# A change to a kernel

A Trainium2 kernel in raw Bass. Each change is traced through the code before it is run; then its result is given, and at the end why.

## The inputs

From the reference program:

~~~python
D_MODEL = 2048
BATCH = 1
SEQ = 256
DEPTH = 1
DEC_BATCH = 1
DEC_SEQ = 256
PAST_LEN = 128
RET_HEADS = 8
RET_DK = 128
RET_DV = 128
RET_QK = RET_HEADS * RET_DK
RET_WIDTH = RET_HEADS * RET_DV
CHUNK = 128
DIFF_HEADS = 8
DIFF_DQK = 64
DIFF_DV = 128
DIFF_QK = DIFF_HEADS * 2 * DIFF_DQK
DIFF_WIDTH = DIFF_HEADS * DIFF_DV
Q_BLOCK = 128
MIX_WIDTH = RET_WIDTH + DIFF_WIDTH
P_IN = 2 * RET_QK + 2 * RET_WIDTH + 2 * DIFF_QK + DIFF_WIDTH
PEER_HEADS = 8
PEER_NKEYS = 128
PEER_N = PEER_NKEYS * PEER_NKEYS
PEER_QDIM = 256
PEER_TOPK = 16
TOKEN_BLOCK = 128
EPS = 1e-6
kernel_name = "hybrid_retention_diffattn_peer_encoder"
_drawn_inputs = setup_inputs
def setup_inputs(seed: int = 0) -> dict:
    key = jax.random.key(seed)
    ks = jax.random.split(key, 32)
    f32 = jnp.float32
    nrm = lambda k, shape, s: jax.random.normal(k, shape, f32) * s
    base_logit = jnp.log(2.0 ** (5.0 + jnp.arange(RET_HEADS, dtype=f32)) - 1.0)
    return {
        "x_prompt": nrm(ks[0], (BATCH, SEQ, D_MODEL), 1.0),
        "x_sample": nrm(ks[1], (DEC_BATCH, DEC_SEQ, D_MODEL), 1.0),
        "c_prompt": nrm(ks[2], (BATCH, D_MODEL), 1.0),
        "c_sample": nrm(ks[3], (DEC_BATCH, D_MODEL), 1.0),
        "ada_w": nrm(ks[4], (DEPTH, D_MODEL, 6 * D_MODEL), 0.5 * D_MODEL ** -0.5),
        "ada_b": nrm(ks[5], (DEPTH, 6 * D_MODEL), 0.02),
        "mix_pre_w": 1.0 + nrm(ks[6], (DEPTH, D_MODEL), 0.02),
        "mix_post_w": 1.0 + nrm(ks[7], (DEPTH, D_MODEL), 0.02),
        "ffn_pre_w": 1.0 + nrm(ks[8], (DEPTH, D_MODEL), 0.02),
        "ffn_post_w": 1.0 + nrm(ks[9], (DEPTH, D_MODEL), 0.02),
        "w_in": nrm(ks[10], (DEPTH, D_MODEL, P_IN), D_MODEL ** -0.5),
        "w_out": nrm(ks[11], (DEPTH, MIX_WIDTH, D_MODEL), MIX_WIDTH ** -0.5),
        "ret_decay_fwd": base_logit[None] + nrm(ks[12], (DEPTH, RET_HEADS), 0.1),
        "ret_decay_bwd": base_logit[None] + nrm(ks[13], (DEPTH, RET_HEADS), 0.1),
        "ret_gn_w": 1.0 + nrm(ks[14], (DEPTH, RET_WIDTH), 0.02),
        "diff_lambda_q1": nrm(ks[15], (DEPTH, DIFF_DQK), 0.1),
        "diff_lambda_k1": nrm(ks[16], (DEPTH, DIFF_DQK), 0.1),
        "diff_lambda_q2": nrm(ks[17], (DEPTH, DIFF_DQK), 0.1),
        "diff_lambda_k2": nrm(ks[18], (DEPTH, DIFF_DQK), 0.1),
        "diff_subln_w": 1.0 + nrm(ks[19], (DEPTH, DIFF_DV), 0.02),
        "peer_w_query": nrm(ks[20], (DEPTH, D_MODEL, PEER_HEADS * PEER_QDIM), D_MODEL ** -0.5),
        "peer_sub_keys": nrm(ks[21], (DEPTH, PEER_HEADS, 2, PEER_NKEYS, PEER_QDIM // 2), (PEER_QDIM // 2) ** -0.5),
        "peer_u": nrm(ks[22], (DEPTH, PEER_N, D_MODEL), D_MODEL ** -0.5),
        "peer_v": nrm(ks[23], (DEPTH, PEER_N, D_MODEL), D_MODEL ** -0.5),
    }
def setup_inputs(seed=0):
    import zlib
    import numpy as np
    out = dict(_drawn_inputs(seed))
    spreads = {}
    factors = {'ffn_post_w': 8.0, 'ret_gn_w': 2.908}
    for name, (base, spread) in spreads.items():
        noise = np.random.default_rng([zlib.crc32(name.encode()), seed]).standard_normal(out[name].shape)
        drawn = base * np.exp(spread * noise) if base else spread * noise
        out[name] = __import__('jax').numpy.asarray(drawn.astype(out[name].dtype))
    for name, factor in factors.items():
        out[name] = (out[name] * factor).astype(out[name].dtype)
    return out
~~~

## The kernel

This version passes the check below. Parts that the changes do not touch are left out, as marked.

~~~python
import math
import numpy as np
P = 128
D = 2048
KD = D // P
SEQ = 256
GROUPS = 2
TPG = SEQ // P
NT = GROUPS * TPG
T = NT * P
HEADS = 8
DQK = 64
MODS = 6
NB = 512
ADA_BLOCKS = 2 * D // NB
LATE = (MODS - 2) * KD
PIECE = D // 2
PIECES = 2 * LATE // 8
WT = KD * P
WV = KD // 4 * 3 * P
EPS = 1e-6
LAM_INIT = 0.8 - 0.6 * math.exp(-0.3 * 0)
PEER_HEADS = 8
NKEYS = 128
TOPK = 16
SLOTS = PEER_HEADS * TOPK
WOC = 256
RSQRT_MAGIC = 0x5F3759DF
LOWEST = -3.0e38
GATHERED = 1
DT = NT - GATHERED
ND = DT * P
RING = 4
HALF = D // 2
PAIRS = NKEYS // 2
def build_program(nc, x, ct, c_rows, ada_w, ada_wt, ada_b, rows, w_t, w_v, w_o, w_q, keys_t, decay, lams, post1, pre2, post2,
# ... lines 37 to 41 left out
    ALU, ACT, AX = mybir.AluOpType, mybir.ActivationFunctionType, mybir.AxisListType.X
    ds = bass.ds
    with ExitStack() as ctx:
        def sbuf(name, shape, dtype=f32):
            return ctx.enter_context(nc.sbuf_tensor("sb_" + name, shape, dtype))
        def semaphore(name):
            return ctx.enter_context(nc.semaphore(name))
# ... lines 49 to 52 left out
        big_x, big_h, big_m, big_w = (arena[:, a:a + n] for a, n in zip((X0, H0, M0, W0), sizes))
        small = sbuf("small", [P, 11264])
        def placed(name, at, shape, dtype=f32):
            return nc.alloc_sbuf_tensor_at("sb_" + name, shape, dtype, offset=base + 4 * at)
        def rounded(name, at, shape):
            return placed(name, at, shape, f32r)
# ... lines 59 to 70 left out
        def carver(arena):
            at = [0]
            def take(n):
                at[0] += n
                assert at[0] <= arena.shape[1], at[0]
                return arena[:, at[0] - n:at[0]]
            return take
        take = carver(small)
        k_t, q_t, dk_t, dq_t = (take(T) for _ in range(4))
        vd = take(NT * 2 * P).rearrange("p (t m c) -> p t m c", t=NT, m=2)
# ... lines 81 to 84 left out
        decay_tab = take(384)
        ret_p = take(GROUPS * 512).rearrange("p (g s t) -> p g s t", g=GROUPS, s=TPG)
        soft = take(4 * 512).rearrange("p (u m k) -> p u m k", u=4, m=2)
        attn = take(4 * SEQ).rearrange("p (u k) -> p u k", u=4)
        attn_t = take(4 * SEQ).rearrange("p (u s q) -> p u s q", u=4, s=TPG)
        alibi = take(2 * SEQ).rearrange("p (t k) -> p t k", t=TPG)
        take = carver(small)
        keys_sb = take(2 * PEER_HEADS * NKEYS)
        qt_sb = take(2 * T).rearrange("p (m t) -> p m t", m=2)
# ... lines 94 to 96 left out
        slot_keys = take(2 * NT * SLOTS).rearrange("p (m t s) -> p m t s", m=2, t=NT)
        eidx = small[:, 8192:8704].bitcast(u32).rearrange("p (t s) -> p t s", t=NT)
        gates = small[:, 8704:9216].rearrange("p (t s) -> p t s", t=NT)
        mod_rows = small[0:GROUPS, 0:2 * NB].rearrange("g (r n) -> g r n", r=2)
        cols_in = small[:, 6 * NB + 256:6 * NB + 384]
        lam_in = small[:, 6 * NB:6 * NB + 4 * DQK].rearrange("p (v d) -> p v d", v=4)
        bias_rows = small[0:GROUPS, 3 * NB:5 * NB].rearrange("g (r n) -> g r n", r=2)
        ada_ring = [big_w[:, 0:8192], big_h]
        silu_r, silu_re = (small[0:GROUPS * KD, a:a + P] for a in (4096, 4096 + P))
        silu_b = big_x[:, 0:GROUPS * D].rearrange("p (g d) -> p g d", g=GROUPS)
        col_ring = big_x[:, GROUPS * D:GROUPS * D + 4 * PIECE].rearrange("p (r d) -> p r d", r=4)
        ada_ring = [a.rearrange("p (k n) -> p k n", k=KD) for a in ada_ring]
        mix_hi = rounded("mix_hi", X0, [P, KD, T])
        mix_lo = rounded("mix_lo", M0, [P, KD, T])
        post1_sb, pre2_sb = (small[:, i * D:(i + 1) * D] for i in (1, 2))
        coefs = [[big_w[:, i * D:(i + 1) * D] for i in (4, 5, 6)], [small[:, 3 * D:4 * D], small[:, 4 * D:5 * D], big_w[:, 0:D]]]
        wq_ring = [big_w[:, 4096:8192], big_w[:, 8192:12288]]
        wq_ring = [w.rearrange("p (k n) -> p k n", k=KD) for w in wq_ring]
        h2_t = placed("h2_t", M0, [P, KD, T])
        gather_ring = small[:, 0:RING * D].rearrange("p (r d) -> p r d", r=RING)
        by_slot = small[:, 0:3 * ND].rearrange("p (v n) -> p v n", v=3)
        hot = small[:, 2048:6144].rearrange("p (r v x k) -> p r v x k", r=4, v=2, x=4)
        table_sb = arena[:, H0 + D:H0 + D + NKEYS * P].rearrange("p (i n) -> p i n", i=NKEYS)
        at = H0 + D
        raw_ring = placed("raw_ring", at, [P, 2, D])
        at += 2 * D
        g_ring = arena[:, at:at + 2 * ND].rearrange("p (r n) -> p r n", r=2)
        gelu_sb = arena[:, at + 2 * ND:at + 4 * ND].rearrange("p (r n) -> p r n", r=2)
        w_ring = arena[:, at + 4 * ND:at + 6 * ND].rearrange("p (r n) -> p r n", r=2)
        at += 6 * ND
        raw_hi = rounded("raw_hi", at, [P, 2, D])
        raw_lo = rounded("raw_lo", at + 2 * D, [P, 2, D])
        at = W0 + D
        h2_hi = rounded("h2_hi", at, [P, KD, ND])
        h2_lo = rounded("h2_lo", at + KD * ND, [P, KD, ND])
        wraw_ring = placed("wraw_ring", at, [P, 2, 2, ND])
        w_hi = rounded("w_hi", at + 4 * ND, [P, 2, 2, ND])
        w_lo = rounded("w_lo", at + 8 * ND, [P, 2, 2, ND])
        y_dense = arena[:, at + 12 * ND:at + 12 * ND + DT * D].rearrange("p (t d) -> p t d", t=DT)
        acc = big_h[:, 0:D]
        gate2_sb, post2_sb, out_sb, out2_sb = (small[:, i * D:(i + 1) * D] for i in range(4))
        take = carver(tiny)
        ss_x = take(8)
        rstd_x = take(8)
        nt_a, nt_b, nt_y = take(8), take(8), take(8)
        silu_c = take(2 * KD)
        silu_e = take(2 * KD)
        lg_all = take(2 * HEADS)
        lg_t = [take(2 * HEADS) for _ in range(3)]
        lg_h = take(2)
        lam_dot = take(4)
        lam = take(2)
        bn6 = take(NT * 6).rearrange("p (t s) -> p t s", t=NT)
        mv = take(NT * 2).rearrange("p (t s) -> p t s", t=NT)
        nmax = take(4 * 2).rearrange("p (u m) -> p u m", u=4)
        esum = take(4 * 2).rearrange("p (u m) -> p u m", u=4)
        coef = take(4 * 2).rearrange("p (u m) -> p u m", u=4)
        iota = sbuf("iota", [P, NKEYS])
        iota16 = iota[:, 0:TOPK]
        stage = [take(RING).bitcast(u32) for _ in range(2)]
        hid = take(RING)
        ss_out = take(4)
        dif_ss = take(4)
        sub_w = take(1)
        hid_all = take(SLOTS)
        mod_cols = hid_all.rearrange("p (g c) -> p g c", g=GROUPS)
        mod_part = take(4 * 8).rearrange("p (s g c) -> p s g c", s=2, g=GROUPS)
        ret_out = sbuf("ret_out", [P, 8 * P])
        h_tmp = ret_out[:, :].rearrange("p (r t) -> p r t", r=2)
# ... lines 166 to 170 left out
        mod_bias, mod_late = tops[:, 0:P], tops[:, P:2 * P]
        take = carver(tops)
        top_v = take(2 * NT * TOPK).rearrange("p (m t k) -> p m t k", m=2, t=NT)
        top_i = take(2 * NT * TOPK).bitcast(u32).rearrange("p (m t k) -> p m t k", m=2, t=NT)
        top_if = take(2 * NT * TOPK).rearrange("p (m t k) -> p m t k", m=2, t=NT)
        best_v = take(NT * TOPK).rearrange("p (t k) -> p t k", t=NT)
        best_p = take(NT * TOPK).bitcast(u32).rearrange("p (t k) -> p t k", t=NT)
        part_u = take(NT * TOPK).bitcast(u32)
        part_f = take(NT * TOPK)
        pick = take(2 * NT * TOPK).rearrange("p (m t k) -> p m t k", m=2, t=NT)
        soft_e = take(NT * TOPK)
        pair_id = take(NT * TOPK).rearrange("p (t k) -> p t k", t=NT)
        psum = ctx.enter_context(nc.psum_tensor("ps_all", [P, 8 * NB], f32))
        def bank(i):
            return psum[:, i * NB:(i + 1) * NB]
        names = """consts rows_in x_in cols_in sumsq silu_e silu colsT cols_ev a1_cols lg_e lam_e lg_rdy
            silu_rows silu_out silu_in col_in0 col_in1 col_in2 col_in3 col_a col_used late_cols late_t late_row late_out bias_in
            ada_in0 ada_in1 ada_mm ada_row mod_out0 mod_out1 xs xtr h_tmp h_high h_low
            w_in0 w_in1 w_high w_low mix_out mix_in alibi_in proj proj_ev gate
            dlog dtab ret_s ret_pd ret_v ret_n dif_s dif_sd dif_m dif_e dif_c dif_t dif_te dif_v dif_sq dif_n out_t out_te
            mix_hi mix_lo wo_half wo_mm wo_act wo_dve coef_in gate1_in shift2_in coef o_sq x1 x1_sq h2 grp_done h2tr h2tr_ev
            wq_in0 wq_in1 key_in q_mm q_ev sc_mm sc_dve gl_in gl_exp eidx_rdy
            h2_hi h2_lo g_fin bs_t bs_ev g_ones g_hot g_mm g_ev g_out g_quarter0 g_quarter1 g_quarter2 g_quarter3 ru_in0 ru_in1 rg_in0 rg_in1 raw_hi raw_lo up_mm gelu w_rdy w_out0 w_out1
            h2_ps stage gr_in0 gr_in1 gr_in2 gr_in3 gr_used hid_rdy hid_gelu slot_w
            rv_in0 rv_in1 rw_in0 rw_in1 whi wlo down_mm down_ev acc_sq y y_out fin_in
            dve act spare""".split()
        S = {n: semaphore("s_" + n) for n in names}
        block = ctx.enter_context(nc.Block())
        def wait(eng, name, value):
            if not isinstance(value, int) or value > 0:
                eng.wait_ge(S[name], value)
        def wait_alone(eng, name, value):
            wait(eng, name, value)
            eng.sem_inc(S["spare"], 1)
        PRE1, GN, SUB = 4 * KD, 5 * KD, 5 * KD + HEADS
        MOD_ROWS = 2 * 2 * KD
        def groups_of(unit):
            return unit // TPG, unit % TPG
        @block.sync
        def _(sp):
            sp.dma_start(silu_c, ct).then_inc(S["consts"], 16)
            sp.dma_start(silu_r, c_rows).then_inc(S["consts"], 16)
            sp.dma_start(ident[:, :], ident_c).then_inc(S["consts"], 16)
            sp.dma_start(iota[:, :], iota_c).then_inc(S["consts"], 16)
            sp.dma_start(lg_all, decay.partition_broadcast(P)).then_inc(S["rows_in"], 16)
            sp.dma_start(lam_in, lams.partition_broadcast(P)).then_inc(S["rows_in"], 16)
            sp.dma_start(cols_in[MOD_ROWS:MOD_ROWS + KD + HEADS + 1, :], rows).then_inc(S["cols_in"], 16)
            def ada_load(n, r):
                sp.dma_start(ada_ring[r], ada_w[ds(n, 1)].rearrange("a p k n -> p (a k) n")).then_inc(S[f"ada_in{r}"], 16)
                sp.dma_start(bias_rows[:, r, :], ada_b[:, ds(n * NB, NB)].partition_broadcast(GROUPS)).then_inc(S[f"ada_in{r}"], 16)
            def mod_store(n, r):
                sp.wait_ge(S["ada_row"], n + 1)
                sp.dma_start(mod_d[:, ds(n * NB, NB)], mod_rows[:, r, :]).then_inc(S[f"mod_out{r}"], 16)
            for r in range(2):
                ada_load(r, r)
# ... lines 226 to 237 left out
            sp.wait_ge(S["silu_out"], 16)
            for g in range(GROUPS):
                sp.dma_start(cols_in[g * 2 * KD:(g + 1) * 2 * KD, :],
                             mod_d[g, 0:2 * D].rearrange("(r c) -> r c", c=P)).then_inc(S["cols_in"], 16)
            def piece_load(h, n):
                wait(sp, "w_low", 8 * h + n - 1)
                if n < 4:
                    sp.dma_start(w_raw[:, n % 2, :], w_t[ds(h, 1), n].rearrange("a p k c -> p (a k c)")).then_inc(S[f"w_in{n % 2}"], 16)
                else:
                    sp.dma_start(w_raw[:, n % 2, 0:WV], w_v[ds(h, 1), n - 4].rearrange("a p k c -> p (a k c)"))\
                        .then_inc(S[f"w_in{n % 2}"], 16)
            def col_load(h, n):
                if not (isinstance(h, int) and h == 0 and n < 4):
                    wait(sp, "col_used", h * PIECES + n - 3)
                sp.dma_start(col_ring[:, n % 4, :], ada_wt[ds(h, 1), n // 2, :, n % 2, :].rearrange("a p k -> p (a k)"))\
                    .then_inc(S[f"col_in{n % 4}"], 16)
            def mix_store(a):
                sp.wait_ge(S["out_te"], 2 * a + 2)
                for w in range(2):
                    sp.dma_start(mix_d[w, ds(a, 1)].rearrange("a p t -> p (a t)"), mix_out_sb[:, w, :]).then_inc(S["mix_out"], 16)
# ... lines 258 to 275 left out
            sp.wait_ge(S["xtr"], KD)
            for g in range(GROUPS):
                sp.dma_start(silu_b[:, g, :], silu_d[g:g + 1, :].partition_broadcast(P)).then_inc(S["silu_in"], 16)
            sp.wait_ge(S["silu_in"], 32)
            head_loads(0, first=True)
# ... lines 281 to 287 left out
            def wo_load(b, half):
                wait(sp, "w_low", 8 * HEADS + 2 * b + half - 1)
                sp.dma_start(w_raw[:, half, :], w_o[ds(b, 1), half].rearrange("a p k n -> p (a k n)")).then_inc(S[f"w_in{half}"], 16)
# ... lines 291 to 293 left out
            def coef_load(g, n):
                v = (2, 4, 3)[n]
                return sp.dma_start(coefs[g][n], mod_d[g:g + 1, v * D:(v + 1) * D].partition_broadcast(P))
            def mix_load(heads):
                sp.wait_ge(S["mix_out"], 32 * heads.stop)
                for w in range(2):
                    sp.dma_start(mix_t[:, w * HEADS + heads.start:w * HEADS + heads.stop, :], mix_d[w, heads].rearrange("a p t -> p a t"))\
                        .then_inc(S["mix_in"], 16)
            mix_load(slice(0, HEADS - 1))
            sp.wait_ge(S["col_used"], HEADS * PIECES)
            for g in range(GROUPS):
                sp.dma_start(mod_bias[g * LATE:(g + 1) * LATE, :], ada_b[0, 2 * D:MODS * D].rearrange("(c p) -> c p", p=P))\
                    .then_inc(S["bias_in"], 16)
            mix_store(HEADS - 1)
            mix_load(slice(HEADS - 1, HEADS))
            sp.wait_ge(S["late_row"], 1)
            for g in range(GROUPS):
                sp.dma_start(mod_d[g, 2 * D:MODS * D].rearrange("(c p) -> c p", p=P), mod_late[g * LATE:(g + 1) * LATE, :])\
                    .then_inc(S["late_out"], 16)
            sp.wait_ge(S["late_out"], 32)
            sp.wait_ge(S["out_te"], 2 * HEADS)
            sp.dma_start(post1_sb, post1.partition_broadcast(P)).then_inc(S["coef_in"], 16)
            sp.dma_start(pre2_sb, pre2.partition_broadcast(P)).then_inc(S["coef_in"], 16)
            for g, n in ((1, 0), (1, 1), (0, 2)):
                coef_load(g, n).then_inc(S["coef_in"], 16)
# ... lines 319 to 345 left out
            def u_load(n, r):
                wait(sp, "raw_lo", n - 1)
                sp.dma_start(raw_ring[:, r, :], u_t[ds(n, 1)].rearrange("a p d -> p (a d)")).then_inc(S[f"ru_in{r}"], 16)
            def g_load(n, r):
                wait(sp, "w_rdy", n + 1)
                sp.dma_start(g_ring[:, r, :], g_d[ds(n, 1)].rearrange("a p n -> p (a n)")).then_inc(S[f"rg_in{r}"], 16)
            def up_store(n, r):
                sp.wait_ge(S["w_rdy"], n + 3)
                sp.dma_start(w_d[ds(n, 1)].rearrange("a p n -> p (a n)"), w_ring[:, r, :]).then_inc(S[f"w_out{r}"], 16)
# ... lines 355 to 367 left out
            for r in range(2):
                g_load(NKEYS - 2 + r, r)
                up_store(NKEYS - 4 + r, r)
            for r in range(2):
                up_store(NKEYS - 2 + r, r)
            for r in range(2):
                sp.wait_ge(S[f"w_out{r}"], 16 * NKEYS // 2)
            def down_loads(half, m, r, n):
                wait(sp, "raw_lo", NKEYS + n - 1)
                v = v_tab[ds(m * 2 * P, 2 * P), ds(half * HALF, HALF)].rearrange("(e p) d -> p e d", e=2)
                sp.dma_start(raw_ring[:, r, :].rearrange("p (e d) -> p e d", e=2), v).then_inc(S[f"rv_in{r}"], 16)
                wait(sp, "wlo", n - 1)
                sp.dma_start(wraw_ring[:, r, :, :], w_d[ds(2 * m, 2)].rearrange("e p n -> p e n")).then_inc(S[f"rw_in{r}"], 16)
            sp.wait_ge(S["up_mm"], NKEYS)
            for r in range(2):
                down_loads(0, r, r, r)
            with sp.Fori(1, PAIRS // 2) as i:
                for r in range(2):
                    down_loads(0, 2 * i + r, r, 2 * i + r)
            with sp.Fori(0, PAIRS // 2) as i:
                for r in range(2):
                    down_loads(1, 2 * i + r, r, PAIRS + 2 * i + r)
            sp.wait_ge(S["gr_used"], 2 * SLOTS + RING)
            sp.dma_start(post2_sb, post2.partition_broadcast(P)).then_inc(S["fin_in"], 16)
            for t in range(NT):
                g = t // TPG
                if t % TPG == 0:
                    wait(sp, "y", t)
                    sp.dma_start(gate2_sb, mod_d[g:g + 1, 5 * D:6 * D].partition_broadcast(P)).then_inc(S["fin_in"], 16)
                sp.wait_ge(S["y"], t + 1)
                sp.dma_start(out[t * P:(t + 1) * P, :], out2_sb if t % 2 else out_sb).then_inc(S["y_out"], 16)
            sp.wait_ge(S["y_out"], 16 * NT)
        @block.tensor
        def _(pe):
            mm = nc.tensor.matmul
            def ada_block(i, r):
                n = i * 2 + r
                wait(pe, f"ada_in{r}", 32 * (i + 1))
                wait(pe, "ada_row", n - 1)
                for k in range(KD):
                    last = mm(bank(r)[0:GROUPS, :], silu_c[:, k * GROUPS:(k + 1) * GROUPS], ada_ring[r][:, k, :],
                              start=k == 0, stop=k == KD - 1)
                last.then_inc(S["ada_mm"], 1)
            pe.wait_ge(S["silu"], 1)
            for r in range(2):
                ada_block(0, r)
            with pe.Fori(1, ADA_BLOCKS // 2) as i:
                for r in range(2):
                    ada_block(i, r)
            pe.wait_ge(S["consts"], 64)
            pe.wait_ge(S["cols_in"], 48)
            n_rows = MOD_ROWS + KD + HEADS + 1
            nc.tensor.transpose(bank(3)[:, 0:n_rows], cols_in[0:n_rows, :], ident[0:n_rows, 0:n_rows]).then_inc(S["colsT"], 1)
            pe.wait_ge(S["xs"], NT)
            for k in range(KD):
                wait(pe, "h_tmp", k - 3)
# ... lines 424 to 427 left out
            def split_products(b, parts, start, stop):
                (a_hi, a_lo), (b_hi, b_lo) = parts
                mm(b, a_hi, b_hi, start=start, stop=False)
                mm(b, a_hi, b_lo, start=False, stop=False)
                return mm(b, a_lo, b_hi, start=False, stop=stop)
            def project(h, n):
                wait(pe, "w_low", 8 * h + n + 1)
                r = n % 2
                if n < 4:
                    wait(pe, "gate", 4 * (h - 1) + n + 1)
                    for k in range(KD):
                        c = slice(k * P, (k + 1) * P)
                        last = split_products(bank(n), ((w_high[:, r, c], w_low[:, r, c]), (h_hi[:, k, :], h_lo[:, k, :])),
                                              k == 0, k == KD - 1)
                else:
                    for t in range(NT):
                        if n == 4:
# ... lines 445 to 451 left out
            def ret_scores(a, g):
                wait(pe, "proj_ev", 8 * a + 2)
                wait(pe, "out_te", 2 * (a - 1) + g + 1)
                for s in range(TPG):
                    last = mm(bank(4 + g)[:, s * SEQ:(s + 1) * SEQ], k_t[:, (g * TPG + s) * P:(g * TPG + s + 1) * P],
                              q_t[:, g * SEQ:(g + 1) * SEQ], start=True, stop=True)
                last.then_inc(S["ret_s"], 1)
            def dif_scores(a, u):
                g, m = groups_of(u)
                wait(pe, "proj_ev", 8 * a + 4)
                if u < 2:
                    wait(pe, "dif_n", 4 * (a - 1) + u + 3)
                else:
                    wait(pe, "ret_pd", 2 * a + u - 1)
                b = bank(6 + u if u < 2 else 2 + u)
                for t in range(g * TPG, (g + 1) * TPG):
                    last = mm(b[:, t % TPG * SEQ:(t % TPG + 1) * SEQ], dq_t[m * DQK:(m + 1) * DQK, t * P:(t + 1) * P],
                              dk_t[m * DQK:(m + 1) * DQK, g * SEQ:(g + 1) * SEQ], start=True, stop=True)
                last.then_inc(S["dif_s"], 1)
            def ret_values(a, g):
                wait(pe, "dif_sd", 4 * a + g + 1)
                wait(pe, "ret_pd", 2 * a + g + 1)
                wait(pe, "proj_ev", 8 * a + 6 + 2 * g)
                for tt in range(TPG):
                    for s in range(TPG):
                        last = mm(bank(6 + g)[:, tt * P:(tt + 1) * P], ret_p[:, g, s, tt * P:(tt + 1) * P],
                                  vd[:, g * TPG + s, 0, :], start=s == 0, stop=s == TPG - 1)
                last.then_inc(S["ret_v"], 1)
            def dif_transposes(a, u):
                wait(pe, "dif_c", 4 * a + u + 1)
                if u < 2:
                    wait(pe, "dif_sd", 4 * a + u + 3)
                else:
                    wait(pe, "dif_te", 4 * a + u - 1)
                for s in range(TPG):
                    last = nc.tensor.transpose(bank(4 + u % 2)[:, s * P:(s + 1) * P], attn[:, u, s * P:(s + 1) * P], ident[:, :])
                last.then_inc(S["dif_t"], 1)
            def dif_values(a, u):
                g, qt = groups_of(u)
                wait(pe, "dif_te", 4 * a + u + 1)
                if u < 2:
                    wait(pe, "ret_n", 2 * a + u + 1)
                else:
                    wait(pe, "dif_n", 4 * a + u - 1)
                for s in range(TPG):
                    last = mm(bank(6 + u % 2)[:, 0:P], attn_t[:, u, s, :], vd[:, g * TPG + s, 1, :],
                              start=s == 0, stop=s == TPG - 1)
                last.then_inc(S["dif_v"], 1)
            def out_transposes(a, w):
                wait(pe, "dif_te", 4 * a + 3 + w)
                if w == 0:
                    wait(pe, "ret_n", 2 * a + 2)
                else:
                    wait(pe, "dif_n", 4 * a + 4)
                src = diff_o if w else ret_o
                for t in range(NT):
                    last = nc.tensor.transpose(bank(4 + w)[:, t * P:(t + 1) * P], src[:, t, :], ident[:, :])
                last.then_inc(S["out_t"], 1)
            def head_step(h, a):
                def p(n):
                    if h is not None:
                        project(h, n)
                def step(f, *units):
                    if a is not None:
                        for u in units:
                            f(a, u)
# ... lines 518 to 560 left out
            with pe.Fori(1, D // WOC // 2) as i:
                for r in range(2):
                    wait(pe, "wo_dve" if r else "wo_act", NT * i)
                    wo_block(2 * i + r, r)
            pe.wait_ge(S["wo_act"], NT * D // WOC // 2)
# ... lines 566 to 621 left out
            def down_pair(n, r, first, final):
                wait(pe, "raw_lo", NKEYS + n + 1)
                wait(pe, "wlo", n + 1)
                for e in range(2):
                    start, stop = first and e == 0, final and e == 1
                    for t in range(DT):
                        toks = slice(t * P, (t + 1) * P)
                        hi, lo = w_hi[:, r, e, toks], w_lo[:, r, e, toks]
                        for w, vs in ((hi, raw_hi), (hi, raw_lo), (lo, raw_hi)):
                            for b in range(2):
                                cols_ = slice(e * HALF + b * NB, e * HALF + (b + 1) * NB)
                                last = mm(bank(2 * t + b), w, vs[:, r, cols_], start=start and w is hi and vs is raw_hi,
                                          stop=stop and w is lo)
                last.then_inc(S["down_mm"], 1)
            for half in range(2):
                if half:
                    pe.wait_ge(S["down_ev"], 2 * DT)
                for r in range(2):
                    down_pair(half * PAIRS + r, r, r == 0, False)
# ... lines 641 to 646 left out
        def _(act):
# ... lines 648 to 665 left out
            def split_high(h, n):
                wait(act, f"w_in{n % 2}", 16 * (4 * h + n // 2 + 1))
                wait(act, "proj", 8 * h + n - 1)
                w = WT if n < 4 else WV
                acti(w_high[:, n % 2, 0:w], w_raw[:, n % 2, 0:w], ACT.Copy).then_inc(S["w_high"], 1)
            def decay_exp(a):
                act.wait_ge(S["dlog"], a + 1)
                wait(act, "ret_pd", 2 * a)
                acti(decay_tab, decay_log, ACT.Exp).then_inc(S["dtab"], 1)
            def evacuate(h, n):
                wait(act, "proj", 8 * h + min(n + 1, 4) if n < 4 else 8 * h + 8)
                if n < 4:
                    wait(act, "ret_s" if n < 2 else "dif_s", 2 * h if n < 2 else 4 * h)
                    dst = (k_t, q_t, dk_t, dq_t)[n]
                    acti(dst, bank(n), ACT.Copy, scale=P ** -0.5 if n == 0 else 1.0).then_inc(S["proj_ev"], 1)
                else:
                    t = n - 4
# ... lines 683 to 689 left out
            def soft_exp(a, u):
                wait(act, "dif_m", 4 * a + u // TPG * TPG + 2)
                for m in range(2):
                    last = acti(soft[:, u, m, :], soft[:, u, m, :], ACT.Exp, scale=DQK ** -0.5, bias=nmax[:, u, m:m + 1],
                                accum_out=esum[:, u, m:m + 1])
                last.then_inc(S["dif_e"], 1)
            def attn_evacuate(a, u):
                wait(act, "dif_t", 4 * a + u + 1)
                wait(act, "dif_v", 4 * (a - 1) + u + 1)
                acti(attn_t[:, u, :, :], bank(4 + u % 2)[:, 0:SEQ].rearrange("p (s q) -> p s q", s=TPG), ACT.Copy)\
                    .then_inc(S["dif_te"], 1)
            def dif_square(a, u):
                wait(act, "dif_v", 4 * a + u + 1)
                acti(soft[:, u, 0, 0:P], bank(6 + u % 2)[:, 0:P], ACT.Square, accum_out=dif_ss[:, u:u + 1])\
                    .then_inc(S["dif_sq"], 1)
            def out_evacuate(a, w):
                if not (isinstance(a, int) and a == 0):
                    wait_alone(act, "mix_out", 32 * a)
                wait_alone(act, "out_t", 2 * a + w + 1)
                scale = sub_w if w else cols[:, ds(GN + a, 1)]
                acti(mix_out_sb[:, w, :], bank(4 + w), ACT.Copy, scale=scale).then_inc(S["out_te"], 1)
            def head_step(h, a, last=False):
                def split(*ns):
                    if h is not None:
                        for n in ns:
                            if n < 8:
                                split_high(h, n)
                            elif not last:
                                split_high(h + 1, n - 8)
                def p(*ns):
                    if h is not None:
                        for n in ns:
                            evacuate(h, n)
                def step(f, *units):
                    if a is not None:
                        for u in units:
                            f(a, u)
# ... lines 727 to 762 left out
            def wo_high(b, half):
                wait(act, f"w_in{half}", 16 * (4 * HEADS + b + 1))
                if not (isinstance(b, int) and b == 0):
                    wait(act, "wo_mm" if half else "wo_half", NT * b if half else b)
                acti(w_high[:, half, :], w_raw[:, half, :], ACT.Copy).then_inc(S["w_high"], 1)
            def wo_turn(i, last=False):
                wo_high(2 * i + 1, 0)
                for t in range(NT):
                    wait_alone(act, "wo_mm", (2 * i) * NT + t + 1)
                    acti(o_sb[:, t, ds(2 * i * WOC, WOC)], bank(t)[:, 0:WOC], ACT.Copy).then_inc(S["wo_act"], 1)
                wo_high(2 * i + 1, 1)
                if not last:
                    for half in range(2):
                        wo_high(2 * i + 2, half)
# ... lines 777 to 788 left out
            def h2_evacuate(t):
                for kk in range(4):
                    act.wait_ge(S["h2tr"], 4 * t + kk + 1)
                    acti(h2_t[:, 4 * kk:4 * kk + 4, t * P:(t + 1) * P], bank(kk).rearrange("p (j c) -> p j c", j=4), ACT.Copy)\
                        .then_inc(S["h2tr_ev"], 1)
# ... lines 794 to 801 left out
            def query_evacuate(i):
                for r in range(2):
                    for m in range(2):
                        hd = i * 2 + r
                        wait(act, "q_mm", 2 * hd + m + 1)
                        wait(act, "sc_mm", 2 * (hd - 1) + m + 1)
                        acti(qt_sb[:, m, :], bank(m), ACT.Copy).then_inc(S["q_ev"], 1)
# ... lines 809 to 829 left out
            def high_part(n, r, sem, count):
                wait(act, f"{sem}_in{r}", count)
                return acti(raw_hi[:, r, :], raw_ring[:, r, :], ACT.Copy)
            def up_gelu(n, r):
                wait(act, "up_mm", n + 1)
                wait(act, "w_rdy", n + 1)
                acti(gelu_sb[:, r, :], bank(4 + r)[:, 0:ND], ACT.Gelu).then_inc(S["gelu"], 1)
# ... lines 837 to 850 left out
            def down_parts(n, r, uses):
                wait(act, "down_mm", n - 1)
                high_part(n, r, "rv", 16 * (uses + 1)).then_inc(S["raw_hi"], 1)
                wait(act, f"rw_in{r}", 16 * (uses + 1))
                acti(w_hi[:, r, :, :], wraw_ring[:, r, :, :], ACT.Copy).then_inc(S["whi"], 1)
            def down_evacuate(half):
                act.wait_ge(S["down_mm"], (half + 1) * PAIRS)
                for t in range(DT):
                    last = acti(y_dense[:, t, half * HALF:(half + 1) * HALF], psum[:, 2 * t * NB:2 * (t + 1) * NB], ACT.Copy)
                    last.then_inc(S["down_ev"], 2)
            for r in range(2):
                down_parts(r, r, 0)
# ... lines 863 to 871 left out
            down_evacuate(1)
            act.wait_ge(S["down_ev"], 4 * DT)
            act.wait_ge(S["gr_used"], 2 * SLOTS + RING)
            for t in range(NT):
                wait(act, "acc_sq", t)
                acti(junk, acc if t == 0 else y_dense[:, t - 1, :], ACT.Square, accum_out=ss_out[:, t:t + 1]).then_inc(S["acc_sq"], 1)
        @block.vector
        def _(dve):
            vec = nc.vector
            chain = [0]
            def link(ins):
                chain[0] += 1
                ins.then_inc(S["dve"], 1)
                dve.wait_ge(S["dve"], chain[0])
            class Chain:
                def __init__(self, before, turn, per_turn):
                    self.base, self.n, self.per_turn = turn * per_turn + before, 0, per_turn
                def __call__(self, ins, alone=False):
                    self.n += 1
                    ins.then_inc(S["dve"], 1)
                    (wait_alone if alone else wait)(dve, "dve", self.base + self.n)
                def done(self):
                    assert self.n == self.per_turn, self.n
            def rsqrt(link, out_, v, y, a):
                link(vec.tensor_scalar(a.bitcast(i32), v.bitcast(i32), 1, None, ALU.logical_shift_right))
                link(vec.tensor_scalar(y.bitcast(i32), a.bitcast(i32), -1.0, float(RSQRT_MAGIC), ALU.mult, ALU.add))
                for n in range(4):
                    link(vec.scalar_tensor_tensor(a, y, -0.5, y, ALU.mult, ALU.mult))
                    link(vec.tensor_tensor(a, a, v, ALU.mult))
                    link(vec.scalar_tensor_tensor(out_ if n == 3 else y, a, 1.5, y, ALU.add, ALU.mult))
            RSQRT = 14
# ... lines 903 to 933 left out
            def ada_row(i, r):
                wait(dve, "ada_mm", i * 2 + r + 1)
                wait(dve, f"mod_out{r}", 16 * i)
                vec.tensor_tensor(mod_rows[:, r, :], bank(r)[0:GROUPS, :], bias_rows[:, r, :], ALU.add).then_inc(S["ada_row"], 1)
            for r in range(2):
                ada_row(0, r)
# ... lines 940 to 954 left out
            def h_low_part(k):
                dve.wait_ge(S["h_high"], k + 1)
                vec.tensor_tensor(h_lo[:, k, :], h_tmp[:, k % 2, :], h_hi[:, k, :].bitcast(f32), ALU.subtract).then_inc(S["h_low"], 1)
# ... lines 958 to 969 left out
            def decay_logs(a, link):
                wait(dve, "dtab", a)
                dve.sem_inc(S["spare"], 1)
                link(vec.tensor_copy(lg_h, lg_all[:, ds(2 * a, 2)]))
                link(vec.tensor_scalar(decay_log, dist[:, 1, :], lg_h[:, 1:2], None, ALU.mult))
                vec.scalar_tensor_tensor(decay_log, dist[:, 0, :], lg_h[:, 0:1], decay_log, ALU.mult, ALU.add).then_inc(S["dlog"], 1)
            def ret_decay(a, g, link):
                wait(dve, "ret_s", 2 * a + g + 1)
                wait(dve, "dtab", a + 1)
                wait(dve, "ret_v", 2 * (a - 1) + g + 1)
                for s in range(TPG):
                    last = vec.tensor_tensor(ret_p[:, g, s, :], bank(4 + g)[:, s * SEQ:(s + 1) * SEQ],
                                             decay_tab[:, P * (1 - s):P * (1 - s) + SEQ], ALU.mult)
                last.then_inc(S["ret_pd"], 1)
            def dif_soft(a, u, link):
                g, m = groups_of(u)
                units = slice(g * TPG, (g + 1) * TPG)
                wait(dve, "alibi_in", 16 * (a + 1))
                wait(dve, "dif_s", 4 * a + u + 1)
                b = bank(6 + u if u < 2 else 2 + u)
                vec.tensor_tensor(soft[:, units, m, :], b.rearrange("p (t k) -> p t k", t=TPG), alibi, ALU.add)\
                    .then_inc(S["dif_sd"], 1)
                wait(dve, "dif_sd", 4 * a + u + 1)
                link(vec.tensor_reduce(nmax[:, units, m], soft[:, units, m, :], axis=AX, op=ALU.max, negate=True))
                vec.tensor_scalar(nmax[:, units, m], nmax[:, units, m], DQK ** -0.5, None, ALU.mult).then_inc(S["dif_m"], 1)
            def dif_combine(a, u, link):
                wait(dve, "dif_e", 4 * a + u + 1)
                wait(dve, "dif_t", 4 * (a - 1) + u + 1)
                link(vec.reciprocal(coef[:, u, :], esum[:, u, :]))
                vec.tensor_scalar(coef[:, u, 1:2], coef[:, u, 1:2], lam[:, 0:1], None, ALU.mult)
                link(vec.tensor_scalar(attn[:, u, :], soft[:, u, 0, :], coef[:, u, 0:1], None, ALU.mult))
                vec.scalar_tensor_tensor(attn[:, u, :], soft[:, u, 1, :], coef[:, u, 1:2], attn[:, u, :], ALU.mult, ALU.add)\
                    .then_inc(S["dif_c"], 1)
# ... lines 1003 to 1020 left out
            def dif_norm(a, pair, link):
                wait(dve, "dif_sq", 4 * a + 2 * pair + 2)
                wait(dve, "out_t", 2 * a)
                link(vec.tensor_scalar(nt_a[:, 0:2], dif_ss[:, 2 * pair:2 * pair + 2], 1.0 / P, EPS, ALU.mult, ALU.add))
                rsqrt(link, nt_y[:, 4:6], nt_a[:, 0:2], nt_y[:, 0:2], nt_b[:, 0:2])
                for j in range(2):
                    vec.tensor_scalar(diff_o[:, 2 * pair + j, :], bank(6 + j)[:, 0:P], nt_y[:, 4 + j:5 + j], None, ALU.mult)\
                        .then_inc(S["dif_n"], 1)
            def silu_gate(h, t, link):
                wait(dve, "proj_ev", 8 * h + 5 + t)
                link(vec.tensor_scalar(e_g[:, t, :], e_g[:, t, :], 1.0, None, ALU.add))
                link(vec.reciprocal(e_g[:, t, :], e_g[:, t, :]))
                vec.tensor_tensor(gate[:, t, :], e_g[:, t, :], bank(t)[:, P:2 * P], ALU.mult).then_inc(S["gate"], 1)
            def late_pieces(h, pieces):
                for n in pieces:
                    c, half, place = n // 2, n % 2, n % 4
                    w = col_ring[:, place, :]
                    silu = [silu_b[:, g, half * PIECE:(half + 1) * PIECE] for g in range(GROUPS)]
                    wait(dve, f"col_in{place}", 16 * (h * (PIECES // 4) + n // 4 + 1))
                    wait(dve, "col_used", h * PIECES + n)
                    vec.tensor_tensor_reduce(out=products, in0=w, in1=silu[0], scale=1.0, scalar=0.0, op0=ALU.mult, op1=ALU.add,
                                             accum_out=mod_part[:, half, 0, c:c + 1]).then_inc(S["col_a"], 1)
                    wait(dve, "col_a", h * PIECES + n + 1)
                    vec.tensor_tensor_reduce(out=w, in0=w, in1=silu[1], scale=1.0, scalar=0.0, op0=ALU.mult, op1=ALU.add,
                                             accum_out=mod_part[:, half, 1, c:c + 1]).then_inc(S["col_used"], 1)
            def late_sums(h, link):
                wait(dve, "col_used", (h + 1) * PIECES)
                dve.sem_inc(S["spare"], 1)
                link(vec.tensor_tensor(mod_cols[:, :, ds(h * 8, 8)], mod_part[:, 0, :, :], mod_part[:, 1, :, :], ALU.add))
            def head_step(h, a, link):
                def step(f, *units):
                    if a is not None:
                        for u in units:
                            f(a, u, link)
                def late(*pieces):
                    if h is not None:
                        late_pieces(h, pieces)
                def gates_of(*tiles):
                    if h is not None:
                        for t in tiles:
                            silu_gate(h, t, link)
# ... lines 1062 to 1080 left out
            def plain(ins, alone=False):
                link(ins)
# ... lines 1083 to 1085 left out
            PER_HEAD = 1 + 4 + 8 + 2 * (3 + RSQRT + 1) + 2 * (1 + RSQRT) + 8 + 2
# ... lines 1087 to 1102 left out
            def coef_products(g):
                vec.tensor_tensor(coefs[g][0], coefs[g][0], post1_sb, ALU.mult).then_inc(S["coef"], 1)
                vec.scalar_tensor_tensor(coefs[g][1], coefs[g][1], 1.0, pre2_sb, ALU.add, ALU.mult).then_inc(S["coef"], 1)
# ... lines 1106 to 1116 left out
            for g in range(GROUPS):
                gate1_sb, scale2_sb, shift2_sb = coefs[g]
                dve.wait_ge(S["coef"], 2 * GROUPS)
                if g:
                    dve.wait_ge(S["shift2_in"], 16)
# ... lines 1122 to 1180 left out
            PER_ROUTE = 3 * 3 + 4 + 10 + 1 + 0
# ... lines 1182 to 1207 left out
            def low_part(n, r):
                wait(dve, "raw_hi", n + 1)
                vec.tensor_tensor(raw_lo[:, r, :], raw_ring[:, r, :], raw_hi[:, r, :].bitcast(f32), ALU.subtract).then_inc(S["raw_lo"], 1)
            def up_weights(n, r, uses):
                wait(dve, "gelu", n + 3)
                wait(dve, f"rg_in{r}", 16 * (uses + 1))
                wait(dve, f"w_out{r}", 16 * uses)
                vec.tensor_tensor(w_ring[:, r, :], gelu_sb[:, r, :], g_ring[:, r, :], ALU.mult).then_inc(S["w_rdy"], 1)
            def dot(i, j):
                if j == 0:
                    wait_alone(dve, "hid_rdy", i + 1)
                wait(dve, f"gr_in{j}", 16 * (i + 1))
                vec.tensor_tensor_reduce(out=gather_ring[:, j, :], in0=gather_ring[:, j, :], in1=psum[:, 0:D], scale=1.0, scalar=0.0,
                                         op0=ALU.mult, op1=ALU.add, accum_out=hid[:, j:j + 1]).then_inc(S["gr_used"], 1)
            def dots_done(i):
                wait_alone(dve, "gr_used", (i + 2) * RING)
                vec.tensor_copy(hid_all[:, ds(i * RING, RING)], hid).then_inc(S["hid_rdy"], 1)
# ... lines 1225 to 1241 left out
                    up_weights(n - 2, j % 2, i * 2 + j // 2 - 1)
                dots_done(i)
            for r in range(2):
                up_weights(NKEYS - 2 + r, r, NKEYS // 2 - 1)
            vec.memset(acc, 0.0)
            dve.wait_ge(S["hid_gelu"], 1)
            link(vec.tensor_tensor(hid_all, hid_all, gates[:, 0, :], ALU.mult))
            def down_low(n, r):
                wait(dve, "down_mm", n - 1)
                low_part(NKEYS + n, r)
                wait(dve, "whi", n + 1)
                vec.tensor_tensor(w_lo[:, r, :, :], wraw_ring[:, r, :, :], w_hi[:, r, :, :].bitcast(f32), ALU.subtract).then_inc(S["wlo"], 1)
            def accumulate(i, j):
                wait(dve, f"gr_in{j}", 16 * (SLOTS // RING + i + 1))
                wait_alone(dve, "gr_used", SLOTS + RING + i * RING + j)
                vec.scalar_tensor_tensor(acc, gather_ring[:, j, :], hid_all[:, ds(i * RING + j, 1)], acc, ALU.mult, ALU.add)\
                    .then_inc(S["gr_used"], 1)
            for j in range(RING):
                down_low(j, j % 2)
                accumulate(0, j)
            with dve.Fori(1, SLOTS // RING) as i:
                for j in range(RING):
                    down_low(i * RING + j, j % 2)
                    accumulate(i, j)
            dve.wait_ge(S["acc_sq"], NT)
            link(vec.tensor_scalar(nt_a[:, 0:NT], ss_out[:, 0:NT], 1.0 / D, EPS, ALU.mult, ALU.add))
            rsqrt(link, nt_y[:, 4:4 + NT], nt_a[:, 0:NT], nt_y[:, 0:NT], nt_b[:, 0:NT])
            for t in range(NT):
                y = acc if t == 0 else y_dense[:, t - 1, :]
                o = out2_sb if t % 2 else out_sb
                if t % TPG == 0:
                    dve.wait_ge(S["fin_in"], 16 * (2 + t // TPG))
                    link(vec.tensor_tensor(gate2_sb, gate2_sb, post2_sb, ALU.mult))
                wait(dve, "y_out", 16 * (t - 1))
                link(vec.scalar_tensor_tensor(o, y, nt_y[:, 4 + t:5 + t], gate2_sb, ALU.mult, ALU.mult))
                vec.tensor_tensor(o, o, x_sb[:, t, :], ALU.add).then_inc(S["y"], 1)
        @block.gpsimd
        def _(pool):
            def gathers(table, before, i, parity):
                nc.gpsimd.tensor_copy(stage[parity], eidx[:, 0, ds(i * RING, RING)]).then_inc(S["stage"], 1)
                wait_alone(pool, "stage", before + i + 1)
                for j in range(RING):
                    wait_alone(pool, "gr_used", (before + i) * RING + j + 1)
                    pool.indirect_dma_start(out=gather_ring[:, j, :], out_offset=None, in_=table,
                                            in_offset=bass.IndirectOffsetOnAxis(ap=stage[parity][:, j:j + 1], axis=0))\
                        .then_inc(S[f"gr_in{j}"], 16)
            with pool.Fori(0, HEADS) as h:
                for n in range(8):
                    wait(pool, "w_high", 8 * h + n + 1)
                    w = WT if n < 4 else WV
                    nc.gpsimd.tensor_tensor(w_low[:, n % 2, 0:w], w_raw[:, n % 2, 0:w], w_high[:, n % 2, 0:w].bitcast(f32), ALU.subtract)\
                        .then_inc(S["w_low"], 1)
            with pool.Fori(0, D // WOC) as b:
                for half in range(2):
                    wait(pool, "w_high", 8 * HEADS + 2 * b + half + 1)
                    nc.gpsimd.tensor_tensor(w_low[:, half, :], w_raw[:, half, :], w_high[:, half, :].bitcast(f32), ALU.subtract)\
                        .then_inc(S["w_low"], 1)
            with pool.Fori(0, DT * P // 16) as i:
                for s in range(4):
                    wait_alone(pool, "g_ones", i * 4 + s + 1)
                    gate_of = by_slot[:, 2, ds(i * 16 + s * 4, 4)].unsqueeze(2).to_broadcast([P, 4, NKEYS])
                    nc.gpsimd.tensor_tensor(hot[:, s, 1, :, :], hot[:, s, 1, :, :], gate_of, ALU.mult).then_inc(S["g_hot"], 1)
            for r in range(2):
                pool.wait_ge(S[f"ru_in{r}"], 16)
            pool.wait_ge(S["g_mm"], DT * P // 4 + 4)
            pool.wait_ge(S["g_hot"], DT * P // 4)
            for before, table in ((0, u_tab), (SLOTS // RING, v_tab)):
                with pool.Fori(0, SLOTS // RING // 2) as i:
                    for parity in range(2):
                        gathers(table, before, 2 * i + parity, parity)
_INS = ["x", "ct", "c_rows", "ada_w", "ada_wt", "ada_b", "rows", "w_t", "w_v", "w_o", "w_q", "keys_t", "decay", "lams", "post1", "pre2", "post2",
        "u_t", "u_tab", "v_tab", "ident", "dist", "alibi", "iota"]
def constants():
    s = np.arange(P)[:, None]
    rel = np.arange(384)[None, :] - P - s
    dist = np.stack([np.maximum(rel, 0), np.maximum(-rel, 0)], 1).astype(np.float32)
    slopes = 2.0 ** (-8.0 * np.arange(1, HEADS + 1) / HEADS)
    q = np.arange(SEQ).reshape(TPG, P).T
    away = np.abs(q[:, :, None] - np.arange(SEQ)[None, None, :])
    alibi = (-slopes[:, None, None, None] * DQK ** 0.5 * away[None]).astype(np.float32)
    return {"ident": np.eye(P, dtype=np.float32), "dist": dist, "alibi": alibi,
            "iota": np.tile(np.arange(NKEYS, dtype=np.float32), (P, 1))}
def lay_out(i):
    w_in = i["w_in"][0].reshape(KD, P, 7, HEADS, P)
    rq, rk, rv, rg, dq, dk, dv = (w_in[:, :, n] for n in range(7))
    def blocks(w, n):
        return w.reshape(KD, P, w.shape[1] // n, n).transpose(2, 1, 0, 3)
    a = {
        "x": np.concatenate([i["x_prompt"][0], i["x_sample"][0]], 0),
        "ct": np.concatenate([i["c_prompt"], i["c_sample"]], 0).reshape(GROUPS, KD, P).transpose(2, 1, 0).reshape(P, -1),
        "c_rows": np.concatenate([i["c_prompt"], i["c_sample"]], 0).reshape(GROUPS * KD, P),
        "ada_w": blocks(i["ada_w"][0][:, 0:2 * D], NB),
        "ada_wt": i["ada_w"][0][:, 2 * D:].T.reshape(HEADS, 8, P, 2, PIECE),
# ... lines 1335 to 1348 left out
def kernel(**inputs):
# ... lines 1350 to 1355 left out
    for name in _INS:
        a = np.ascontiguousarray(laid[name])
        arrays[f"in_{name}"] = a
        args.append(nc.dram_tensor(f"in_{name}", a.shape, mybir.dt.from_np(a.dtype), kind="ExternalInput").ap())
    out = nc.dram_tensor("out_0", (T, D), mybir.dt.float32, kind="ExternalOutput").ap()
    mod_d = nc.dram_tensor("mod_scratch", (GROUPS, MODS * D), mybir.dt.float32).ap()
    silu_d = nc.dram_tensor("silu_scratch", (GROUPS, D), mybir.dt.float32).ap()
    mix_d = nc.dram_tensor("mix_scratch", (2, HEADS, P, T), mybir.dt.float32).ap()
    g_d = nc.dram_tensor("table_scratch", (NKEYS, P, ND), mybir.dt.float32).ap()
    w_d = nc.dram_tensor("weights_scratch", (NKEYS, P, ND), mybir.dt.float32).ap()
    build_program(nc, *args, out, mod_d, silu_d, mix_d, g_d, w_d)
    got = run_bass_kernel_spmd(nc, [arrays], core_ids=[0]).results[0]["out_0"]
    return got[0:SEQ][None], got[SEQ:T][None]
~~~

## The check

Each version is built for the chip and then run in the instruction-level simulator with its race detector on. The run must end, and the outputs must be finite and agree with the reference within bounds. A version can fail by a data race, a semaphore race, a deadlock, NaN or inf, wrong values, a read of memory that it has not written, or a refusal by the build. The simulator fills memory that was never written with NaN and refuses most reads of bytes that still belong to an earlier tile.

## Change 1, to the kernel above

~~~diff
--- before.py
+++ after.py
@@ -134,7 +134,8 @@
         w_lo = rounded("w_lo", at + 8 * ND, [P, 2, 2, ND])
         y_dense = arena[:, at + 12 * ND:at + 12 * ND + DT * D].rearrange("p (t d) -> p t d", t=DT)
         acc = big_h[:, 0:D]
-        gate2_sb, post2_sb, out_sb, out2_sb = (small[:, i * D:(i + 1) * D] for i in range(4))
+        post2_sb, out_sb, out2_sb = (small[:, i * D:(i + 1) * D] for i in range(3))
+        gate2_sb = [small[:, i * D:(i + 1) * D] for i in (3, 4)]
         take = carver(tiny)
         ss_x = take(8)
         rstd_x = take(8)
@@ -389,11 +390,9 @@
                     down_loads(1, 2 * i + r, r, PAIRS + 2 * i + r)
             sp.wait_ge(S["gr_used"], 2 * SLOTS + RING)
             sp.dma_start(post2_sb, post2.partition_broadcast(P)).then_inc(S["fin_in"], 16)
+            for g in range(GROUPS):
+                sp.dma_start(gate2_sb[g], mod_d[g:g + 1, 5 * D:6 * D].partition_broadcast(P)).then_inc(S["fin_in"], 16)
             for t in range(NT):
-                g = t // TPG
-                if t % TPG == 0:
-                    wait(sp, "y", t)
-                    sp.dma_start(gate2_sb, mod_d[g:g + 1, 5 * D:6 * D].partition_broadcast(P)).then_inc(S["fin_in"], 16)
                 sp.wait_ge(S["y"], t + 1)
                 sp.dma_start(out[t * P:(t + 1) * P, :], out2_sb if t % 2 else out_sb).then_inc(S["y_out"], 16)
             sp.wait_ge(S["y_out"], 16 * NT)
@@ -1263,17 +1262,17 @@
                 for j in range(RING):
                     down_low(i * RING + j, j % 2)
                     accumulate(i, j)
+            dve.wait_ge(S["fin_in"], 16 * (1 + GROUPS))
+            for g in range(GROUPS):
+                link(vec.tensor_tensor(gate2_sb[g], gate2_sb[g], post2_sb, ALU.mult))
             dve.wait_ge(S["acc_sq"], NT)
             link(vec.tensor_scalar(nt_a[:, 0:NT], ss_out[:, 0:NT], 1.0 / D, EPS, ALU.mult, ALU.add))
             rsqrt(link, nt_y[:, 4:4 + NT], nt_a[:, 0:NT], nt_y[:, 0:NT], nt_b[:, 0:NT])
             for t in range(NT):
                 y = acc if t == 0 else y_dense[:, t - 1, :]
                 o = out2_sb if t % 2 else out_sb
-                if t % TPG == 0:
-                    dve.wait_ge(S["fin_in"], 16 * (2 + t // TPG))
-                    link(vec.tensor_tensor(gate2_sb, gate2_sb, post2_sb, ALU.mult))
                 wait(dve, "y_out", 16 * (t - 1))
-                link(vec.scalar_tensor_tensor(o, y, nt_y[:, 4 + t:5 + t], gate2_sb, ALU.mult, ALU.mult))
+                link(vec.scalar_tensor_tensor(o, y, nt_y[:, 4 + t:5 + t], gate2_sb[t // TPG], ALU.mult, ALU.mult))
                 vec.tensor_tensor(o, o, x_sb[:, t, :], ALU.add).then_inc(S["y"], 1)
         @block.gpsimd
         def _(pool):
~~~

### Trace

1. Hunks in order.
 - Names: `gate2_sb, post2_sb, out_sb, out2_sb` were `small` columns 0, 2048, 4096, 6144. Now `post2_sb` is 0:2048, `out_sb` 2048:4096, `out2_sb` 4096:6144, and `gate2_sb` is a list at 6144:8192 and 8192:10240.
 - Sync queue: two gate2 loads are issued right after post2, all on `fin_in`. The per-group load with `wait(sp, "y", t)` goes.
 - Vector: one wait `fin_in` at 16 * 3 = 48, then two linked products, ahead of the `acc_sq` wait. The per-group wait and product go, and the output product reads `gate2_sb[t // TPG]`.

2. Bounds and shapes. `small` has 11264 columns, and the last new range ends at 10240, so it fits with no new allocation. Each entry is [128, 2048], equal to `post2_sb` and to `y`. The source `mod_d[g:g + 1, 5 * D:6 * D]` broadcast over partitions is the same form as the removed load. All operands are fp32 in SBUF starting at partition 0, which is legal for the vector engine. `gate2_sb` appears in no other printed place, and no printed use still treats it as one access pattern.

3. What lies in 8192:10240, the only columns that the ending did not use before? `eidx` is 8192:8704, `gates` is 8704:9216, and 9216:10240 lies above them. `gather_ring` ends at RING * D = 8192. Could the new DMA overwrite indices still needed by the gathers?
 - The pool copies `eidx[:, 0, ...]` to `stage`, increments `stage`, waits `before + i + 1`, then issues gathers.
 - The last turn is before = 32, i = 31, so it waits for 64 on `stage`. Its gather for j = 3 raises `gr_in3` for the 64th time, to 1024.
 - The last accumulate waits `gr_in3` at 16 * (32 + 31 + 1) = 1024, then raises `gr_used`.
 - The sync queue waits `gr_used` at 2 * 128 + 4 = 260.

4. Does 260 mean the last accumulate? `dots_done(i)` waits `(i + 2) * RING`, so four increments precede the dots. The dots bring 4 + 128 = 132. Accumulate (0, 0) waits 132 and (31, 3) waits 132 + 124 + 3 = 259, itself making 260. Every accumulate waits on its predecessor, so 260 is reached by that one alone. Hence the last `eidx` copy is complete before the new load: copy, `stage`, gather, `gr_in3`, accumulate, `gr_used`.

5. And `gates`? The printed late reader is `link(vec.tensor_tensor(hid_all, hid_all, gates[:, 0, :], ALU.mult))`. `link` waits for its completion before any accumulate is issued. The by-slot transposes of the dense tokens are left out, but their products go into `hot`, counted by `g_hot`, and the pool waits `g_hot` at DT * P // 4 = 96 before the first gather. Those reads precede 260 too.

6. Another tenant of 9216:10240 at the end? The scalar engine writes `junk` during the final squares, and these can run alongside the new DMA because both wait for `gr_used` 260 and neither waits for the other. The definition of `junk` is left out. The printed lines narrow it. Columns 0:4096 of `small` held the old `gate2_sb` and `post2_sb`, loaded after the same `gr_used` 260, and a junk there would already have collided. Columns 8192:10240 hold `coefs[1][1]` from its load until the h2 products, while squares of o and x1 run (`o_sq`, `x1_sq`), though which buffer those squares write is not printed. No printed line puts `junk` in `small`. This remains an unseen line, not a finding.

7. Gather slots under the moved names. `gate2_sb[0]` covers slot 3, `post2_sb` slot 0, `out_sb` slot 1, `out2_sb` slot 2. Slot 3 is last read by accumulate (31, 3), whose increment is the 260th. All three loads sit after that wait on the sync queue. The vector engine writes the out buffers only after `fin_in` 48, which itself follows 260. Both hazards are ordered by completion semaphores.

8. The `fin_in` count. Three DMAs each add 16; nothing else printed raises it. The Trainium skill warns that two DMAs in flight on one semaphore can fill a partial count. Here the wait is for 48, the full sum of all three, so it can be met only when every byte has landed. The old intermediate value 32 is no longer waited for. No semaphore race arises here.

9. DRAM side: `mod_d` columns 5D:6D are written by the late store; the sync queue waits `late_out` 32 before any coefficient load, far earlier on the same queue. Moving the loads earlier in the ending leaves this intact.

10. Removed waits. `wait(sp, "y", 2)` guarded the rewriting of the single gate buffer after tile 1. Each group now has its own buffer, written once by DMA, so nothing remains to guard. The removed vector wait at 48 guarded group 1's load; the hoisted 48 covers it. Did it also order anything about the outputs? At t = 2 the vector waits `y_out` 16 before rewriting `out_sb`. The store of tile 1 may be in flight as well, since the sync queue issues it after `y` 2. The old `fin_in` wait did not wait for either store: the gate load was merely issued behind them, and issue order is not completion order. So the vector's protection at t = 2 is `y_out` 16 with stores 0 and 1 outstanding in both versions, likewise 32 at t = 3 with store 2. On silicon the increments of two stores could mix. That exposure is neither created nor widened by a removed wait.

11. Deadlock? The vector waits `fin_in` after its accumulates. The sync queue reaches the loads after all `down_loads`, which need `raw_lo` and `wlo` from already issued `down_low` work, and after 260. None of it waits for the final vector work. `acc_sq` comes from the scalar engine, which needs `down_mm`, `down_ev` and `gr_used`. No cycle forms.

12. Vector chain. `link` counts in program order; two links moved ahead of the `nt_a` link and two left the loop, so the absolute counts still rise one per instruction. Each product completes before the next instruction, so reads of `gate2_sb[0]` at t = 0, 1 and of `gate2_sb[1]` at t = 2, 3 see finished data. Index: t // 2 gives 0, 0, 1, 1, the same group as the removed `g`. Values are the same product gate2 * post2.

13. Weighing. The riskiest new access is the DMA into 8192:10240 over `eidx` and `gates`; it is closed by `sp.wait_ge(S["gr_used"], 2 * SLOTS + RING)` together with the linked `hid_all` product. The residual doubt is the unprinted place of `junk` and of anything else in 9216:10240. The forecast is a pass.

Verdict before the run: it passes the check (chance of passing: 88 in 100).

### Result

The version failed with a semaphore race.

~~~text
SemaphoreRace: DVE (I-7796) waits for semaphore $238 s_y_out >= 16, which can be met by SP (I-831) (incremented it to 16) and also by SP (I-833) (incremented it to 32): on hardware the wait may pass after either.
~~~

## Trying a fix

At t = 2, `wait(dve, "y_out", 16 * (t - 1))` asks for 16, meant as store 0. SP I-831 is that store, printed as reaching 16; SP I-833 is store 1, printed as reaching 32. The vector engine has already given `y` 2, so both may be in flight. Store 1's increment is ordered neither after the wait nor after store 0's. The removed `fin_in` wait at 48 followed a load queued behind both stores, whose completion increments come after their writes on shared engines; likely that settled both counts first. Step 10 names the mixture but calls it unchanged. At t = 3, the wait for 32 has the same slip with store 2. Ordering each store after earlier completions cures both, without a new semaphore or reload.

~~~diff
--- before.py
+++ after.py
@@ -395,4 +395,5 @@
             for t in range(NT):
                 sp.wait_ge(S["y"], t + 1)
+                wait(sp, "y_out", 16 * t)
                 sp.dma_start(out[t * P:(t + 1) * P, :], out2_sb if t % 2 else out_sb).then_inc(S["y_out"], 16)
             sp.wait_ge(S["y_out"], 16 * NT)
~~~

Before store t the sync queue waits for 16 * t, the full sum of the earlier stores. Store 1 then increments after store 0's counted increment, and store 2 after those of stores 0 and 1, so the vector waits at 16 and 32 are unambiguous. The stores waited for are already issued, so no cycle forms, and the final 64 stands. The remaining risk is the unprinted place of `junk` against columns 8192:10240. Chance of passing: 89 in 100.

The patched version passed the check.

The run confirms that the fault is gone and nothing behind it fails, so the doubt about `junk` did not come true. No run tested the waits at t = 2 and t = 3 apart, and the patched version was not run on a chip. The patch cures the fault with more order than needed: store 3 waits too, though `y` 4, which it needs, already comes after the last vector wait on `y_out`. In this patch the price is that no two stores overlap.

## Why change 1 failed

A wait for a partial count races with an increment that it leaves out when that increment may still be in flight and is ordered neither after the wait nor after the counted ones; the message applies this rule. The Trainium skill's page on DMA agrees: each engine adds its own +1, so DMAs in flight fill each other's count. A chip could overwrite `out_sb` while a slow engine still reads it (not run). Before the change, the second gate load covered this line.

The trace in hindsight. Step 10 met the fault and dismissed it. It saw "stores 0 and 1 outstanding", even that "the increments of two stores could mix", yet it placed this "in both versions" and claimed "The old `fin_in` wait did not wait for either store" and that the exposure was "neither created nor widened by a removed wait". That was false.

The Trainium skill's DMA page says a semaphore increment is a strongly ordered write that lands after every earlier write from that engine. The 128-row shapes suggest that the stores and the load all use 16 engines, so the full 48 covered both stores. The slogan about issue order was applied without that part of the page. Listing what the old 48 implied about `y_out`, and what the hoisted 48 no longer implies, would have shown the loss.

Step 8 weighed shared counts for `fin_in` only. Step 13 then put the remaining doubt on `junk` and left `y_out` out; the patched version passed without any change to `junk`.

To carry over. When a DMA load is hoisted ahead of stores on its queue, check whether the wait on that load also proved those stores finished. If so, a later wait on a partial count of a semaphore shared by the stores has lost that cover, and each increment that it leaves out and that may still be in flight must be ordered after the wait or after the counted ones in some other way, or go to another semaphore, or the wait must ask for the full sum.
